# A change to a kernel

A Trainium2 kernel in Tile. Each change is traced through the code before it is run; then its result is given, and at the end why.

## The inputs

From the reference program:

~~~python
D_MODEL = 1024
BATCH = 1
SEQ = 512
DEPTH = 1
D_MIX = D_MODEL
D_CONV = D_MIX // 2
D_ATTN = D_MIX - D_CONV
CONV_WIDTH = 3
CONV_GROUPS = 8
HEAD_DIM = 64
V_DIM = 2 * HEAD_DIM
N_HEADS = D_ATTN // V_DIM
Q_WIDTH = N_HEADS * 2 * HEAD_DIM
D_IN = 3 * D_CONV + 2 * Q_WIDTH + N_HEADS * V_DIM
Q_BLOCK = 128
N_EXPERT_GROUPS = 4
EXPERTS_PER_GROUP = 8
TOP_K = 2
D_EXPERT = D_MODEL // 2
EPS = 1e-6
kernel_name = "hymba_conv_diffattn_hmoe_layer"
_drawn_inputs = setup_inputs
def setup_inputs(seed: int = 0) -> dict:
    key = jax.random.key(seed)
    ks = jax.random.split(key, 20)
    f32 = jnp.float32
    G, E, F = N_EXPERT_GROUPS, EXPERTS_PER_GROUP, D_EXPERT
    def nrm(k, shape, scale):
        return jax.random.normal(k, shape, f32) * scale
    return {
        "x": nrm(ks[0], (BATCH, SEQ, D_MODEL), 1.0),
        "attn_norm_g": 1.0 + nrm(ks[1], (DEPTH, D_MODEL), 0.02),
        "w_in": nrm(ks[2], (DEPTH, D_MODEL, D_IN), D_MODEL ** -0.5),
        "conv_w": nrm(ks[3], (DEPTH, CONV_WIDTH, D_CONV), CONV_WIDTH ** -0.5),
        "conv_out_g": 1.0 + nrm(ks[4], (DEPTH, D_CONV), 0.02),
        "q_norm_g": 1.0 + nrm(ks[5], (DEPTH, HEAD_DIM), 0.02),
        "k_norm_g": 1.0 + nrm(ks[6], (DEPTH, HEAD_DIM), 0.02),
        "lambda_q1": nrm(ks[7], (DEPTH, HEAD_DIM), 0.1),
        "lambda_k1": nrm(ks[8], (DEPTH, HEAD_DIM), 0.1),
        "lambda_q2": nrm(ks[9], (DEPTH, HEAD_DIM), 0.1),
        "lambda_k2": nrm(ks[10], (DEPTH, HEAD_DIM), 0.1),
        "attn_subln_g": 1.0 + nrm(ks[11], (DEPTH, V_DIM), 0.02),
        "w_out": nrm(ks[12], (DEPTH, D_MIX, D_MODEL), D_MIX ** -0.5),
        "ffn_norm_g": 1.0 + nrm(ks[13], (DEPTH, D_MODEL), 0.02),
        "w_router_group": nrm(ks[14], (DEPTH, D_MODEL, G), D_MODEL ** -0.5),
        "w_router_expert": nrm(ks[15], (DEPTH, D_MODEL, G * E), D_MODEL ** -0.5),
        "w_exp_gate": nrm(ks[16], (DEPTH, G, E, D_MODEL, F), D_MODEL ** -0.5),
        "w_exp_up": nrm(ks[17], (DEPTH, G, E, D_MODEL, F), D_MODEL ** -0.5),
        "w_exp_down": nrm(ks[18], (DEPTH, G, E, F, D_MODEL), F ** -0.5),
    }
def setup_inputs(seed=0):
    import zlib
    import numpy as np
    out = dict(_drawn_inputs(seed))
    spreads = {}
    factors = {'conv_out_g': 9.578,
     'q_norm_g': 2.965,
     'k_norm_g': 3.057,
     'lambda_q2': 4.067,
     'lambda_k2': 6.71,
     'attn_subln_g': 11.789,
     'lambda_q1': 8.0,
     'lambda_k1': 8.0,
     'ffn_norm_g': 5.679}
    for name, (base, spread) in spreads.items():
        noise = np.random.default_rng([zlib.crc32(name.encode()), seed]).standard_normal(out[name].shape)
        drawn = base * np.exp(spread * noise) if base else spread * noise
        out[name] = __import__('jax').numpy.asarray(drawn.astype(out[name].dtype))
    for name, factor in factors.items():
        out[name] = (out[name] * factor).astype(out[name].dtype)
    return out
~~~

## The kernel

This version passes the check below. Parts that the changes do not touch are left out, as marked.

~~~python
import math
from contextlib import ExitStack
import concourse.bass as bass
import concourse.tile as tile
from concourse import mybir
from concourse._compat import with_exitstack
F32 = mybir.dt.float32
F32R = mybir.dt.float32r
F16 = mybir.dt.float16
BF = mybir.dt.bfloat16
I32 = mybir.dt.int32
AF = mybir.ActivationFunctionType
OP = mybir.AluOpType
AX = mybir.AxisListType
P = 128
D = 1024
S = 512
NT = S // P
KD = D // P
NG = 4
NEG = 8
NE = NG * NEG
FE = 512
SLOTS = 64
NH = 4
HD = 64
EPS = 1e-6
# ... lines 28 to 34 stand in the diff
          ffn_norm_g, w_router_group, w_router_expert, w_exp_gate, w_exp_up, w_exp_down, out):
    nc = tc.nc
    V, A, T = nc.vector, nc.scalar, nc.tensor
    cons = ctx.enter_context(tc.tile_pool(name="cons", bufs=1))
    ring = ctx.enter_context(tc.tile_pool(name="ring", bufs=RING))
    ps_cm = tc.tile_pool(name="ps1", bufs=1, space=bass.MemoryType.PSUM)
    psum = ps_cm.__enter__()
    BANKS = {"A": 2, "K": 2, "S": 2, "T": 1, "O": 1}
    ctx.enter_context(tc.manual_schedule())
    def bank(tag, name, shape=(P, 512)):
        return psum.tile(list(shape), F32, name=name, tag=tag, bufs=BANKS[tag])
    def rtile(name, shape, dt=F32):
        return ring.tile(list(shape), dt, name=name, tag="w")
    def bc(ap, n):
        return ap.to_broadcast(n)
    c1_cm = tc.tile_pool(name="c1", bufs=1, reuse_waits="tile")
    c1 = c1_cm.__enter__()
    ws_cm = tc.tile_pool(name="ws", bufs=2, side="right", reuse_waits="tile")
    ws = ws_cm.__enter__()
    pt_cm = tc.tile_pool(name="pt", bufs=1, reuse_waits="tile")
    pt = pt_cm.__enter__()
    pq_cm = tc.tile_pool(name="pq", bufs=1, reuse_waits="tile")
    pq = pq_cm.__enter__()
    tiles = []
# ... lines 59 to 72 left out
    def load_w(n):
        while n_loaded[0] <= min(n, len(tiles) - 1):
# ... lines 75 to 77 left out
            raws[i] = ws.tile([P, nk, ncol], F32, name="raw", tag="raw", bufs=3)
            nc.sync.dma_start(raws[i], w[0].rearrange("(k p) f -> p k f", p=P)[:, k0:k0 + nk, c0:c0 + ncol])
    def split_w(i):
        if i < N_END:
            _, k0, nk, c0, ncol = tiles[i]
            his[i] = ws.tile([P, nk, ncol], F32R, name="whi", tag="whi")
            los[i] = ws.tile([P, nk, ncol], F32R, name="wlo", tag="wlo")
            A.activation(his[i], raws[i], AF.Copy)
            if i < 4:
                split_lo(i)
            else:
                add(chain(True), 0 if i < 12 else 2, split_lo, i, key=("lo", i))
    def split_lo(i):
        V.tensor_sub(los[i], raws.pop(i), his[i].bitcast(F32))
        load_w(i + 3)
    def split(hi, lo, raw):
        A.activation(hi, raw, AF.Copy)
        V.tensor_sub(lo, raw, hi.bitcast(F32))
    def mm3(o, lh, ll, rh, rl, start, stop):
        T.matmul(o, lh, rh, start=start, stop=False)
        T.matmul(o, lh, rl, start=False, stop=False)
        T.matmul(o, ll, rh, start=False, stop=stop)
    A.preload_act_table_set("natural_log_exp_and_others")
    y = cons.tile([P, NT, D], F32, name="y")
    xr = x[0].rearrange("(c p) d -> p c d", p=P)
    ga = pq.tile([8, P], F32, name="ga")
    nc.sync.dma_start(ga, attn_norm_g.rearrange("o (k p) -> (o k) p", p=P))
    for i in range(4):
        nc.sync.dma_start(y[:, :, 256 * i:256 * i + 256], xr[:, :, 256 * i:256 * i + 256])
        if i < 3:
            load_w(i)
    jp = pq.tile([P, P], I32, name="jp")
    nc.gpsimd.iota(jp, pattern=[[1, P]], base=0, channel_multiplier=-1)
    gst = pq.tile([27, P], F32, name="gst")
    G = nc.gpsimd
    G.dma_start(gst[0:4], conv_out_g.rearrange("o (k p) -> (o k) p", p=P))
    G.dma_start(gst[4:16], conv_w.rearrange("o w (k p) -> (o w k) p", p=P))
    G.dma_start(gst[16:17], attn_subln_g)
    for r, g in ((17, q_norm_g), (18, k_norm_g)):
# ... lines 117 to 124 stand in the diff
    wr = ring.tile([P, KD, NG + NE], F32, name="wr", tag="w")
    qk_raw = {b: rtile(f"qk{b}", [P, NT, 512]) for b in range(2)}
    G.dma_start(wr[:, :, 0:NG], w_router_group[0].rearrange("(k p) g -> p k g", p=P))
    G.dma_start(wr[:, :, NG:], w_router_expert[0].rearrange("(k p) g -> p k g", p=P))
# ... lines 129 to 134 stand in the diff
    G.iota(prio32, pattern=[[-1, NE]], base=NE, channel_multiplier=0, allow_small_or_imprecise_dtypes=True)
    eidx = cons.tile([P, NE], F32, name="eidx")
    G.iota(eidx, pattern=[[1, NE]], base=0, channel_multiplier=0,
           allow_small_or_imprecise_dtypes=True)
    idf = cons.tile([P, P], F32, name="idf")
    V.tensor_scalar(idf, jp, 0.0, None, op0=OP.is_equal)
    eps = cons.tile([P, 1], F32, name="eps")
    V.memset(eps, EPS)
    def rsqrt(dst, src, scale, pool, n, via=None):
        v = pool.tile([P, n], F32, name="rv", bufs=2)
        z = pool.tile([P, n], F32, name="rz", bufs=2)
        V.tensor_scalar(v, src, scale, EPS, op0=OP.mult, op1=OP.add)
        A.activation(z, v, AF.Ln)
        A.activation(z, z, AF.Exp, scale=-0.5)
        V.scalar_tensor_tensor(v, v, -0.5, z, op0=OP.mult, op1=OP.mult)
        V.tensor_mul(v, v, z)
        V.scalar_tensor_tensor(dst, v, 1.5, z, op0=OP.add, op1=OP.mult)
    tick = [0]
    chains = []
    def chain(first=False):
        c = {"items": [], "last": tick[0]}
        chains.insert(0 if first else len(chains), c)
# ... lines 157 to 159 left out
    def emit(c):
        c["items"].pop(0)[1]()
        c["last"] = tick[0]
    def drain(n):
        for c in list(chains):
            while n and c["items"] and tick[0] - c["last"] >= c["items"][0][0]:
# ... lines 166 to 169 left out
    def upto(key):
        for c in chains:
            while any(k == key for _, _, k in c["items"]):
# ... lines 173 to 181 left out
    def fill(n):
        for _ in range(n):
            if step(gen) == 0:
                return
    gT = cons.tile([P, 35], F32, name="gT")
    pg = bank("A", "pg")
    T.transpose(pg[:, 0:8], ga, idf[0:8, 0:8])
    V.tensor_copy(gT[:, 0:8], pg[:, 0:8])
    ssq = cons.tile([P, NT, 2], F32, name="ssq")
    rstd = cons.tile([P, NT], F32, name="rstd")
    xh = [rtile(f"xh{i}", [P, 4, S], F32R) for i in range(2)]
    xl = [rtile(f"xl{i}", [P, 4, S], F32R) for i in range(2)]
    def x_transposed(k):
        p = bank("SSTO"[k % 4], "pxt", (P, NT, P))
        for c in range(NT):
            T.transpose(p[:, c], y[:, c, k * P:(k + 1) * P], idf)
        p = p.rearrange("p a b -> p (a b)")
        h, l = xh[k // 4][:, k % 4], xl[k // 4][:, k % 4]
        A.activation(h, p, AF.Copy, scale=gT[:, k:k + 1])
        V.scalar_tensor_tensor(l, p, gT[:, k:k + 1], h.bitcast(F32), op0=OP.mult, op1=OP.subtract)
# ... lines 202 to 207 left out
    blk = pt.tile([P, P], F32, name="blk")
    tri = cons.tile([P, P], BF, name="tri")
    onesb = cons.tile([P, P], BF, name="onesb")
    wrg = c1.tile([P, KD, NG + NE], F32, name="wrg")
    g_sub = cons.tile([P, 1], F32, name="g_sub")
    g_q = cons.tile([P, 1], F32, name="g_q")
    nlam = cons.tile([P, 1], F32, name="nlam")
    le2 = cons.tile([P, 2], F32, name="le2")
    g_conv = gT[:, 8:12]
# ... lines 217 to 222 stand in the diff
        G.memset(onesb, 1.0)
        G.memset(onesf, 1.0)
        G.memset(blk, 0.0)
        G.memset(blk[0:HD, 0:HD], 1.0)
        G.memset(blk[HD:P, HD:P], 1.0)
    def consts_b():
        p = bank("T", "pg2")
        T.transpose(p[:, 0:27], gst, idf[0:27, 0:27])
        V.tensor_copy(gT[:, 8:35], p[:, 0:27])
        V.tensor_scalar(g_sub, gT[:, 24:25], 1.0 - LAM0, None, op0=OP.mult)
        V.tensor_scalar(g_q, gT[:, 25:26], HD ** -0.5, None, op0=OP.mult)
    def consts_c():
        lp = lt[:, :, 0]
        V.tensor_mul(lp, lt[:, :, 0], lt[:, :, 1])
        V.tensor_reduce(le2, lp, axis=AX.X, op=OP.add)
        A.activation(le2, le2, AF.Exp)
        V.tensor_sub(nlam, le2[:, 1:2], le2[:, 0:1])
        V.tensor_scalar(nlam, nlam, LAM0, None, op0=OP.subtract)
        V.tensor_mul(wrg, wr, bc(gT[:, 27:35, None], [P, KD, NG + NE]))
    def x_squares(c):
        scr = pq.tile([P, D], F32, name="scr")
        A.activation(scr, y[:, c], AF.Square, accum_out=ssq[:, c, 0:1])
    rb = pt.tile([P, S], F32, name="rb")
    r2b = pt.tile([P, S], F32, name="r2b")
# ... lines 247 to 250 left out
    def rows_diag():
        dg.append(pq.tile([P, NT, P], F32, name="dg"))
        V.tensor_tensor(dg[0], bc(idf[:, None, :], [P, NT, P]), bc(rstd[:, :, None], [P, NT, P]), op=OP.mult)
    def rows_bcast(tag):
        p = bank(tag, "prb", (P, NT, P))
        for c in range(NT):
            T.matmul(p[:, c], onesf, dg[0][:, c], start=True, stop=True)
        p = p.rearrange("p a b -> p (a b)")
        A.activation(rb, p, AF.Copy)
        A.activation(r2b, p, AF.Square)
    def evac_qk(b, p, c):
        q = qk_raw[b][:, c]
        A.activation(q, p, AF.Copy, scale=rstd[:, c:c + 1])
    def squares_qk(b, c):
        sq = pq.tile([P, 512], F32, name="sq", bufs=2)
        A.activation(sq, qk_raw[b][:, c], AF.Square)
        V.tensor_reduce(hs[:, b, c], sq.rearrange("p (h d) -> p h d", d=HD), axis=AX.X, op=OP.add)
# ... lines 268 to 271 left out
    def dup_qk(b, m):
        d = dups[b, m] = pq.tile([P, NT, 2, HD], F32, name="dup", bufs=2)
        src = qk_raw[b][:, :, m * HD:(m + 1) * HD]
        r = hs[:, b, :, m]
        for s, eng in enumerate((G, V)):
            eng.tensor_tensor(d[:, :, s], src, bc(r[:, :, None], [P, NT, HD]), op=OP.mult)
    banks_t = {}
    def trans_qk(b, m, tag):
        p = banks_t[b, m] = bank(tag, "pst", (P, NT, P))
        d = dups.pop((b, m))
        for c in range(NT):
            T.transpose(p[:, c], d[:, c].rearrange("p a b -> p (a b)"), idf)
    def stack_qk(b, m):
        if (b, 'h') not in stack:
            stack[b, 'h'] = [rtile(f"st{b}h{i}", [P, 4, S], F32R) for i in range(2)]
            if b:
                stack[b, 'l'] = [rtile(f"st{b}l{i}", [P, 4, S], F32R) for i in range(2)]
        p = banks_t.pop((b, m)).rearrange("p a b -> p (a b)")
        h = stack[b, 'h'][m // 4][:, m % 4]
        A.activation(h, p, AF.Copy, scale=g_k if b else g_q)
        if b:
            V.scalar_tensor_tensor(stack[b, 'l'][m // 4][:, m % 4], p, g_k, h.bitcast(F32), op0=OP.mult,
                                   op1=OP.subtract)
        else:
            V.scalar_tensor_tensor(h[HD:P], p[HD:P], g_q[HD:P], h[HD:P].bitcast(F32), op0=OP.mult,
                                   op1=OP.subtract)
    def evac_v(p, c):
        if c == 0:
            vt.append(rtile("v", [P, NT, 512]))
        if c % 2:
            V.tensor_scalar(vt[0][:, c], p, rstd[:, c:c + 1], None, op0=OP.mult)
        else:
            A.activation(vt[0][:, c], p, AF.Copy, scale=rstd[:, c:c + 1])
# ... lines 305 to 367 left out
        G.tensor_tensor(l, conv[e], h.bitcast(F32), op=OP.subtract)
# ... lines 369 to 372 left out
    def stream():
        i = 0
        for b in range(3):
            banks = four(b)
            for kk in range(4):
                upto(("lo", i))
                split_w(i + 1)
                for k in range(2):
                    kg = 2 * kk + k
                    for c in range(NT):
                        ts = slice(c * P, (c + 1) * P)
# ... lines 384 to 429 left out
        def out_tile(i, jj, o, first, last):
            for j in range(2):
# ... lines 432 to 434 left out
                for c in range(NT):
                    ts = slice(c * P, (c + 1) * P)
# ... lines 437 to 475 left out
    def softmax_a(h, i):
        n = (i + 1) * P
        s = att[h, i]
        nm = pc.tile([P, 2], F32, name="nm", bufs=2)
        l = pc.tile([P, 2], F32, name="l", bufs=2)
        pp = pc.tile([P, 2, S], F32, name="pp", bufs=2)
        for m in range(2):
            V.tensor_reduce(nm[:, m:m + 1], s[m][:, :n], axis=AX.X, op=OP.max, negate=True)
            A.activation(pp[:, m, :n], s[m][:, :n], AF.Exp, bias=nm[:, m:m + 1], accum_out=l[:, m:m + 1])
        att[h, i] = (pp, l)
    def softmax_b(h, i):
        n = (i + 1) * P
        pp, l = att[h, i]
        if i == 0:
            ho[h, 'c2'] = pc.tile([P, NT, 2], F32, name="hc", bufs=2)
            ho[h, 'c'] = ho[h, 'c2'][:, :, 0]
        rl = ho[h, 'c2'][:, i]
        V.reciprocal(rl, l)
        V.scalar_tensor_tensor(l[:, 1:2], l[:, 0:1], rl[:, 1:2], nlam, op0=OP.mult, op1=OP.mult)
        V.scalar_tensor_tensor(pp[:, 0, :n], pp[:, 1, :n], l[:, 1:2], pp[:, 0, :n], op0=OP.mult, op1=OP.add)
    def a_transposed(h, i):
        pp, _ = att[h, i]
        p = bank("T", "pat", (P, NT, P))
        for c in range(i + 1):
            T.transpose(p[:, c], pp[:, 0, c * P:(c + 1) * P], idf)
        aT = att[h, i] = pc.tile([P, NT, P], F32, name="aT")
        A.activation(aT[:, :i + 1], p[:, :i + 1], AF.Copy)
    def av(h, i):
        aT = att.pop((h, i))
        if i == 0:
            upto(("os", h - 1))
            ho[h] = bank("O", "pav", (P, NT, P))
            ho[h, 'r'] = pc.tile([P, NT], F32, name="ro", bufs=2)
        for c in range(i + 1):
            T.matmul(ho[h][:, i], aT[:, c], vt[0][:, c, h * P:(h + 1) * P], start=(c == 0), stop=(c == i))
    def o_squares(h, i):
        so = pc.tile([P, P], F32, name="so", bufs=2)
        A.activation(so, ho[h][:, i], AF.Square, scale=ho[h, 'c'][:, i:i + 1], accum_out=ho[h, 'r'][:, i:i + 1])
# ... lines 514 to 516 left out
    def o_scale(h):
        on = ho[h, 'n'] = pc.tile([P, NT, P], F32, name="on")
        V.tensor_mul(on, ho[h], bc(ho[h, 'r'][:, :, None], [P, NT, P]))
    def o_transposed(h):
        p = bank("T", "pot", (P, NT, P))
        for i in range(NT):
            T.transpose(p[:, i], ho[h, 'n'][:, i], idf)
        p = p.rearrange("p a b -> p (a b)")
        mhj, mlj = mixed(4 + h)
        A.activation(mhj, p, AF.Copy, scale=g_sub)
        V.scalar_tensor_tensor(mlj, p, g_sub, mhj.bitcast(F32), op0=OP.mult, op1=OP.subtract)
    oc = {}
    def after_av(h, i):
        if i == 0:
            oc[h] = chain()
        add(oc[h], 1, o_squares, h, i)
        if i == NT - 1:
            add(oc[h], 1, o_norm, h)
            add(oc[h], 3, o_scale, h, key=("os", h))
            add(oc[h], 2, o_transposed, h, key=("ot", h))
# ... lines 537 to 539 left out
    pc_cm = tc.tile_pool(name="pc", bufs=1, reuse_waits="tile")
# ... lines 541 to 553 left out
        prev = u
    a_transposed(*prev)
    fill(3)
    av(*prev)
    after_av(*prev)
    fill(18)
    flush()
    pc_cm.__exit__(None, None, None)
# ... lines 562 to 567 stand in the diff
        load_w(N_END + j)
        split(w1h[:, 2 * j:2 * j + 2], w1l[:, 2 * j:2 * j + 2], raws.pop(N_END + j))
    def h_add(c, half, p):
        ys = y[:, c, half * 512:(half + 1) * 512]
        V.tensor_add(ys, ys, p)
        sq = po.tile([P, 512], F32, name="hsq")
        A.activation(sq, ys, AF.Square, accum_out=ssq[:, c, half:half + 1])
    hT = {}
    prs = []
    rc = chain()
    def h_transposed(c, hf):
        if not prs:
            prs.append(bank("A", "pr", (P, NT, NG + NE)))
        p = bank("K", "pht", (P, 4, P))
        for j in range(4):
            k = 4 * hf + j
            T.transpose(p[:, j], y[:, c, k * P:(k + 1) * P], idf)
        hT[c, hf] = po.tile([P, 4, P], F32, name="hT", bufs=2)
        A.activation(hT[c, hf], p, AF.Copy)
    def router(c, hf):
        for j in range(4):
            k = 4 * hf + j
            T.matmul(prs[0][:, c], hT[c, hf][:, j], wrg[:, k], start=(c == 0 and k == 0),
                     stop=(c == NT - 1 and k == KD - 1), skip_group_check=True)
# ... lines 592 to 607 stand in the diff
        mat = (w_exp_gate, w_exp_up)[j % 2] if j < 4 else w_exp_down
        src = mat[0].rearrange("g e a b -> (g e) a b")
        src = src[e] if isinstance(e, int) else src[bass.ds(e, 1)].rearrange("o a b -> (o a) b")
# ... lines 611 to 618 stand in the diff
        i = slot[0] % (RING + MORE)
        slot[0] += 1
        t = rtile("we", [P, *shape]) if i < RING else moe.tile([P, *shape], F32, name="wm", tag=f"wm{i}")
        nc.sync.dma_start(t, src)
        return t
    def pump(limit):
        while loaded[0] < len(pieces) and loaded[0] - consumed[0] < limit:
# ... lines 626 to 634 stand in the diff
        n = rstd[:, c:c + 1]
        v = rtt("hv", 2, bufs=2)
        z = rtt("hz", 1, bufs=2)
        V.tensor_add(v[:, 0:1], ssq[:, c, 0:1], ssq[:, c, 1:2])
        yield
        V.tensor_scalar(v[:, 0:1], v[:, 0:1], 1.0 / D, EPS, op0=OP.mult, op1=OP.add)
        A.activation(z, v[:, 0:1], AF.Ln)
        A.activation(z, z, AF.Exp, scale=-0.5)
        yield
        V.scalar_tensor_tensor(v[:, 1:2], v[:, 0:1], -0.5, z, op0=OP.mult, op1=OP.mult)
        yield
        V.tensor_mul(v[:, 0:1], v[:, 1:2], z)
# ... lines 647 to 665 stand in the diff
    oh2 = rtt("oh2", NT, NE)
    ohm = rtt("ohm", NT, NE, dt=BF)
    rm = rtt("rm", NT, 6)
    def top1(w, v, mx, mp, prio):
        V.tensor_reduce(mx, v, axis=AX.X, op=OP.max)
        yield
        V.scalar_tensor_tensor(w, v, mx, prio, op0=OP.is_equal, op1=OP.mult)
        yield
        V.tensor_reduce(mp, w, axis=AX.X, op=OP.max)
        yield
    def route(c):
        m = [rm[:, c, i:i + 1] for i in range(6)]
        w4 = rtt("w4", NG, bufs=2)
        pen = rtt("pen", NG, bufs=2)
        w32 = rtt("w32", NE, bufs=2)
        d32 = rtt("d32", NE, bufs=2)
        lg = prs[0][:, c, 0:NG]
        yield from top1(w4, lg, m[0], m[1], prio4)
        V.tensor_scalar(pen, w4, m[1], 1.0, op0=OP.is_equal, op1=OP.subtract)
        yield
        V.scalar_tensor_tensor(d32.rearrange("p (g e) -> p g e", g=NG), bc(pen[:, :, None], [P, NG, NEG]), 3.0e38,
                               prs[0][:, c, NG:].rearrange("p (g e) -> p g e", g=NG), op0=OP.mult, op1=OP.add)
        yield
        yield from top1(w32, d32, m[2], m[3], prio32)
        V.tensor_scalar(oh1[:, c], w32, m[3], None, op0=OP.is_equal)
        yield
        V.scalar_tensor_tensor(d32, oh1[:, c], -3.0e38, d32, op0=OP.mult, op1=OP.add)
        yield
        yield from top1(w32, d32, m[4], m[5], prio32)
        V.scalar_tensor_tensor(ohm[:, c], w32, m[5], oh1[:, c], op0=OP.is_equal, op1=OP.add)
        yield
    pps = []
    def positions(c):
        if not pps:
# ... lines 700 to 736 stand in the diff
            yield
    def advance(g, n):
        for _ in range(n):
            next(g, 0)
    tails = [tail(c) for c in range(NT)]
    def out_rest(c, js):
        ts = slice(c * P, (c + 1) * P)
        for j in js:
            mhj, mlj = mixed(j)
            mm3(ob[1][c], mhj[:, ts], mlj[:, ts], w1h[:, j - 4], w1l[:, j - 4], False, j == KD - 1)
    out_rest(0, (4,))
    for c in range(NT):
        out_rest(c, (5,))
        if c:
            router(c - 1, 1)
            advance(tails[c - 1], 9)
        out_rest(c, (6, 7))
# ... lines 754 to 779 stand in the diff
    pump(RING + MORE)
    def gates():
        eg4 = rtt("eg4", NT, NG)
        V.tensor_sub(dg4, prs[0][:, :, 0:NG], bc(rm[:, :, 0, None], [P, NT, NG]))
        V.tensor_sub(m2, rm[:, :, 4], rm[:, :, 2])
        V.tensor_sub(oh2, ohm, oh1)
        V.tensor_mul(dg4, dg4, bc(rstd[:, :, None], [P, NT, NG]))
        V.tensor_mul(m2, m2, rstd)
# ... lines 788 to 791 left out
        gate = rtt("gate", NT)
        V.tensor_reduce(gate, eg4, axis=AX.X, op=OP.add)
        V.reciprocal(gate, gate)
        w12 = rtt("w12", 2, NT)
        V.tensor_scalar(w12[:, 0], e2, 1.0, None, op0=OP.add)
        V.reciprocal(w12[:, 0], w12[:, 0])
        V.tensor_mul(w12[:, 0], w12[:, 0], gate)
        V.tensor_mul(w12[:, 1], w12[:, 0], e2)
# ... lines 800 to 865 stand in the diff
            V.scalar_tensor_tensor(nt, cnt, float(SLOTS * j), nt, op0=OP.is_gt, op1=OP.add)
        V.tensor_copy(inc[:, 0], nt)
        a = 0
        for sh in (1, 2, 4, 8, 16):
            V.tensor_copy(inc[:, 1 - a, 0:sh], inc[:, a, 0:sh])
            V.tensor_add(inc[:, 1 - a, sh:], inc[:, a, sh:], inc[:, a, :NE - sh])
            a = 1 - a
        V.tensor_copy(tot, inc[:, a, NE - 1:NE])
        V.memset(it, 0.0)
        return inc[:, a]
    def lt_(name, *shape, dt=F32):
        return lp.tile([P] + list(shape), dt, name=name)
    oc = out[0].rearrange("(c p) d -> p c d", p=P)
    def overflow(inc):
        n = nc.values_load(tot[0:1, 0:1], min_val=0, max_val=NE)
        with tc.For_i(0, n, 1):
            le = lt_("le", NE)
            ei = lt_("ei", 1)
            eb = lt_("eb", 1)
            V.tensor_scalar(le, inc, it, None, op0=OP.is_le)
            V.tensor_reduce(ei, le, axis=AX.X, op=OP.add)
            V.tensor_mul(le, le, nt)
            V.tensor_reduce(eb, le, axis=AX.X, op=OP.add)
            V.tensor_sub(eb, it, eb)
            V.tensor_scalar(eb, eb, 1.0, float(SLOTS), op0=OP.add, op1=OP.mult)
            V.tensor_scalar(it, it, 1.0, None, op0=OP.add)
            eint = lt_("eint", 1, dt=I32)
            V.tensor_copy(eint, ei)
            dyn = nc.sync.value_load(eint[0:1, 0:1], min_val=0, max_val=NE - 1)
            w = [load_piece(dyn, j) for j in range(6)]
# ... lines 896 to 1044 stand in the diff
        'w_exp_gate', 'w_exp_up', 'w_exp_down']
_OUTS = [((1, 512, 1024), 'float32')]
def kernel(**inputs):
    import numpy as _np
    import concourse.bacc as _bacc
    import concourse.tile as _tile
    from concourse import mybir as _mybir
    from concourse.bass_utils import run_bass_kernel_spmd as _run
    nc = _bacc.Bacc("TRN2", target_bir_lowering=False, num_devices=1)
    arrays, args = {}, []
    for name in _INS:
# ... lines 1056 to 1059 left out
        args.append(nc.dram_tensor(f"in_{name}_dram", a.shape, _mybir.dt.from_np(a.dtype), kind="ExternalInput").ap())
    for i, (shape, dtype) in enumerate(_OUTS):
        dt = _mybir.dt.from_np(_np.dtype(dtype))
        args.append(nc.dram_tensor(f"out_{i}_dram", shape, dt, kind="ExternalOutput").ap())
# ... lines 1064 to 1068 left out
~~~

## The check

Each version is built for the chip and then run in the instruction-level simulator with its race detector on. The run must end, and the outputs must be finite and agree with the reference within bounds. A version can fail by a data race, a semaphore race, a deadlock, NaN or inf, wrong values, a read of memory that it has not written, or a refusal by the build. The simulator fills memory that was never written with NaN and refuses most reads of bytes that still belong to an earlier tile. Tile gives a tile its slot at its first write; tiles of one tag take their slots in the order in which the code first writes them, while other ready work may be reordered; a deadlock over slots is found when the kernel is built.

## Change 1, to the kernel above

~~~diff
--- before.py
+++ after.py
@@ -28,7 +28,8 @@
 LAM0 = 0.8 - 0.6 * math.exp(0.0)
 RING = 16
 MORE = 1
-UP = 4096.0
+NONE = 2047
+PAIRS = NE // 2
 @with_exitstack
 def layer(ctx: ExitStack, tc: tile.TileContext, x, attn_norm_g, w_in, conv_w, conv_out_g,
           q_norm_g, k_norm_g, lambda_q1, lambda_k1, lambda_q2, lambda_k2, attn_subln_g, w_out,
@@ -117,8 +118,6 @@
         for h in range(2):
             G.dma_start(gst[r:r + 1, h * HD:(h + 1) * HD], g)
     G.dma_start(gst[19:27], ffn_norm_g.rearrange("o (k p) -> (o k) p", p=P))
-    gf = cons.tile([P, KD], F32, name="gf")
-    G.dma_start(gf, ffn_norm_g.rearrange("o (p k) -> (o p) k", k=KD))
     lt = ring.tile([P, 2, 2, HD], F32, name="lt", tag="w")
     for i, l in enumerate((lambda_q1, lambda_k1, lambda_q2, lambda_k2)):
         G.dma_start(lt[:, i // 2, i % 2, :], bass.AP(tensor=l.tensor, offset=l.offset, ap=[[0, P], [1, HD]]))
@@ -129,6 +128,9 @@
     slots = cons.tile([P, SLOTS], F32, name="slots")
     G.iota(slots, pattern=[[1, SLOTS]], base=1, channel_multiplier=0,
            allow_small_or_imprecise_dtypes=True)
+    tokcol = cons.tile([P, NT], F32, name="tokcol")
+    G.iota(tokcol, pattern=[[P, NT]], base=-NONE, channel_multiplier=1, allow_small_or_imprecise_dtypes=True)
+    tok16 = cons.tile([P, NT], F16, name="tok16")
     prio4 = cons.tile([P, NG], F32, name="prio4")
     G.iota(prio4, pattern=[[-1, NG]], base=NG, channel_multiplier=0, allow_small_or_imprecise_dtypes=True)
     prio32 = cons.tile([P, NE], F32, name="prio32")
@@ -217,6 +219,7 @@
     g_cw = gT[:, 12:24]
     g_k = gT[:, 26:27]
     def consts_a():
+        V.tensor_copy(tok16, tokcol)
         V.tensor_scalar(idb, jp, 0.0, None, op0=OP.is_equal)
         V.tensor_scalar(maskb, jp, 0.0, -3.0e38, op0=OP.is_gt, op1=OP.mult)
         V.tensor_scalar(tri, jp, 0.0, None, op0=OP.is_gt)
@@ -562,6 +565,8 @@
     pt_cm.__exit__(None, None, None)
     po_cm = tc.tile_pool(name="po", bufs=1, reuse_waits="tile")
     po = po_cm.__enter__()
+    gfb = po.tile([P, D], F32, name="gfb")
+    A.dma_start(gfb, bass.AP(tensor=ffn_norm_g.tensor, offset=ffn_norm_g.offset, ap=[[0, P], [1, D]]))
     w1h = po.tile([P, 4, 512], F32R, name="w1h")
     w1l = po.tile([P, 4, 512], F32R, name="w1l")
     def split_rest(j):
@@ -592,16 +597,19 @@
     fill(1000)
     flush()
     ws_cm.__exit__(None, None, None)
-    hp = ctx.enter_context(tc.tile_pool(name="hp", bufs=1, side="right", reuse_waits="tile"))
-    hh = hp.tile([P, NT, KD, P], F32R, name="hh")
-    hl = hp.tile([P, NT, KD, P], F16, name="hl")
     kp = ctx.enter_context(tc.tile_pool(name="kp", bufs=1, side="right", reuse_waits="tile"))
     comb = kp.tile([P, NT, NE], F32, name="comb")
     posm = kp.tile([P, NT, NE], F32, name="posm")
     cnt = kp.tile([P, NE], F32, name="cnt")
     rt_cm = tc.tile_pool(name="rt", bufs=1, side="right", reuse_waits="tile")
     rt = rt_cm.__enter__()
-    pieces = [(e, j) for e in range(NE) for j in range(6)]
+    pieces = []
+    for q in range(PAIRS):
+        pieces += [(2 * q, j) for j in range(4)]
+        if q:
+            pieces += [(2 * q - 2 + h, 4 + j) for j in range(2) for h in range(2)]
+        pieces += [(2 * q + 1, j) for j in range(4)]
+    pieces += [(NE - 2 + h, 4 + j) for j in range(2) for h in range(2)]
     loaded, consumed, slot = [0], [0], [0]
     wt = {}
     def w_src(e, j):
@@ -611,8 +619,6 @@
         if j < 4:
             return src.rearrange("(p k) f -> p k f", k=KD)[:, 4 * (j // 2):4 * (j // 2) + 4], (4, 512)
         src = src.rearrange("(p k) f -> p k f", k=4)
-        if isinstance(e, int) and e == NE - 1:
-            return src[:, :, 512 * (j - 4):512 * (j - 4) + 512], (4, 512)
         return src[:, 2 * (j - 4):2 * (j - 4) + 2], (2, 1024)
     def load_piece(e, j):
         src, shape = w_src(e, j)
@@ -626,9 +632,9 @@
             wt[pieces[loaded[0]]] = load_piece(*pieces[loaded[0]])
             loaded[0] += 1
     pump(RING - 4)
-    r4 = cons.tile([P, NT], F32, name="r4")
-    gfu = cons.tile([P, KD], F32, name="gfu")
-    V.tensor_scalar(gfu, gf, 1.0 / UP, None, op0=OP.mult)
+    dram = ctx.enter_context(tc.tile_pool(name="dram", bufs=1, space=bass.MemoryType.DRAM))
+    hrow = dram.tile([S, D], F32, name="hrow")
+    crow = dram.tile([S, NE], F32, name="crow")
     def rtt(name, *shape, dt=F32, bufs=1):
         return rt.tile([P] + list(shape), dt, name=name, bufs=bufs)
     def h_norm(c):
@@ -647,19 +653,11 @@
         yield
         V.scalar_tensor_tensor(n, v[:, 0:1], 1.5, z, op0=OP.add, op1=OP.mult)
         yield
-        V.tensor_scalar(r4[:, c:c + 1], n, UP, None, op0=OP.mult)
-        yield
         t = po.tile([P, KD, P], F32, name="ht")
-        k = KD if c < NT - 1 else 4
-        A.activation(t, hsrc(c), AF.Copy, scale=r4[:, c:c + 1])
-        A.activation(hh[:, c], t, AF.Copy)
-        G.tensor_tensor(hl[:, c, 0:k], t[:, 0:k], hh[:, c, 0:k].bitcast(F32), op=OP.subtract)
-        yield
-    def hsrc(c):
-        return y[:, c].rearrange("p (q k) -> p k q", k=KD)
-    def h_low(c, k, n):
-        V.scalar_tensor_tensor(hl[:, c, k:k + n], hsrc(c)[:, k:k + n], r4[:, c:c + 1],
-                               hh[:, c, k:k + n].bitcast(F32), op0=OP.mult, op1=OP.subtract)
+        V.scalar_tensor_tensor(t, y[:, c].rearrange("p (q k) -> p k q", k=KD), n,
+                               gfb.rearrange("p (q k) -> p k q", k=KD), op0=OP.mult, op1=OP.mult)
+        A.dma_start(hrow[c * P:(c + 1) * P, :], t.rearrange("p k q -> p (k q)"))
+        yield
     dg4 = rtt("dg4", NT, NG)
     m2 = rtt("m2", NT)
     oh1 = rtt("oh1", NT, NE)
@@ -700,37 +698,11 @@
             pps.append(bank("A", "ppos", (P, NT + 1, NE)))
         for cc in range(c + 1):
             T.matmul(pps[0][:, c], tri if cc == c else onesb, ohm[:, cc], start=(cc == 0), stop=(cc == c))
-    ohr = [None]
-    ohf = [None]
-    def one_hot_tiles(pool, n=4):
-        ohr[0] = pool.tile([P, NT, n, SLOTS], F32R, name=f"oh{n}")
-        ohf[0] = pool.tile([P, NT, n, SLOTS], F16, name=f"ohf{n}")
-    def one_hot(pos, n, c):
-        V.tensor_tensor(ohr[0][:, c, 0:n], bc(slots[:, None, :], [P, n, SLOTS]),
-                        bc(pos[:, c, :, None], [P, n, SLOTS]), op=OP.is_equal)
-        A.activation(ohf[0][:, c, 0:n], ohr[0][:, c, 0:n].bitcast(F32), AF.Copy)
     def place(c):
         V.scalar_tensor_tensor(posm[:, c], pps[0][:, c], 1.0, ohm[:, c], op0=OP.add, op1=OP.mult)
-        one_hot(posm[:, :, 0:4], 4, c)
-    gb = []
-    def gather_part(ks, cs, n, first, last):
-        for k in ks:
-            for c in cs:
-                o = gb[k // 2][:, k % 2, :n * SLOTS]
-                T.matmul(o, hh[:, c, k], ohr[0][:, c, 0:n], start=(first and k % 2 == 0 and c == cs[0]), stop=False,
-                         skip_group_check=True)
-                T.matmul(o, hl[:, c, k], ohf[0][:, c, 0:n], start=False,
-                         stop=(last and k % 2 == 1 and c == cs[-1]), skip_group_check=True)
-    xg = [None]
-    def gather_out(k2, n):
-        g, m = xg[0], n * SLOTS
-        k = 2 * k2
-        A.activation(g[:, k, :m], gb[k2][:, 0, :m], AF.Copy, scale=gfu[:, k:k + 1])
-        V.tensor_scalar(g[:, k + 1, :m], gb[k2][:, 1, :m], gfu[:, k + 1:k + 2], None, op0=OP.mult)
-    one_hot_tiles(kp)
     def tail(c):
         gn, gr = h_norm(c), route(c)
-        for g in (gn, gr, gn, gr, gr, gr, gn, gr, gn, gr, gn, gr, gn, gr, gn, gr):
+        for g in (gn, gr, gn, gr, gr, gr, gn, gr, gn, gr, gn, gr, gn, gr):
             next(g)
             yield
         for _ in gr:
@@ -754,26 +726,18 @@
         h_add(c, 1, ob[1][c])
         if c < NT - 1:
             out_rest(c + 1, (4,))
-        else:
-            gb.extend(bank(t, "pxg", (P, 2, 4 * SLOTS)) for t in "SSTO")
-            gather_part(range(2), (0,), 4, True, False)
         h_transposed(c, 1)
         if c > 1:
             positions(c - 2)
             place(c - 2)
         if c:
             advance(tails[c - 1], 50)
-    gather_part(range(2, KD), (0,), 4, True, False)
     router(NT - 1, 1)
-    gather_part(range(KD), (1,), 4, False, False)
-    advance(tails[3], 6)
     positions(NT - 2)
     place(NT - 2)
-    gather_part(range(KD), (2,), 4, False, False)
     advance(tails[3], 50)
     positions(NT - 1)
     place(NT - 1)
-    h_low(3, 4, 4)
     po_cm.__exit__(None, None, None)
     c1_cm.__exit__(None, None, None)
     moe = ctx.enter_context(tc.tile_pool(name="moe", bufs=1, reuse_waits="tile"))
@@ -800,66 +764,99 @@
         V.tensor_mul(oh1, oh1, bc(w12[:, 0, :, None], [P, NT, NE]))
         V.tensor_mul(oh2, oh2, bc(w12[:, 1, :, None], [P, NT, NE]))
         V.tensor_add(comb, oh1, oh2)
-    def gather_k2(k2, n):
-        gb[k2] = bank("B", "pxg", (P, 2, 4 * SLOTS))
-        gather_part((2 * k2, 2 * k2 + 1), range(NT), n, True, True)
-        gather_out(k2, n)
-    def gate_up(w, es, p, ks):
-        for k in ks:
-            l = xg[0][:, k, es * SLOTS:(es + 1) * SLOTS]
-            T.matmul(p[0:SLOTS], l, w[2 * (k // 4)][:, k % 4], start=(k == 0), stop=(k == KD - 1))
-            T.matmul(p[SLOTS:P], l, w[2 * (k // 4) + 1][:, k % 4], start=(k == 0), stop=(k == KD - 1))
-    def activate(p):
-        t = moe.tile([P, FE], F32, name="act")
-        sil, act = t[SLOTS:P], t[0:SLOTS].rearrange("s (c q) -> s c q", c=4)
-        A.activation(sil, p[0:SLOTS], AF.Silu)
-        V.tensor_mul(act.rearrange("s c q -> s q c"), sil.rearrange("s (q c) -> s q c", c=4),
-                     p[SLOTS:P].rearrange("s (q c) -> s q c", c=4))
-        return act
-    def spread(es):
-        p = bank("A", "pst2", (SLOTS, NT, P))
+        A.dma_start(crow.rearrange("(c p) e -> p c e", p=P), comb)
+    HS = (slice(0, SLOTS), slice(SLOTS, P))
+    vcol = kp.tile([P, PAIRS], F32, name="vcol")
+    tokrow = kp.tile([P, S], F32, name="tokrow")
+    G.iota(tokrow, pattern=[[1, S]], base=-NONE, channel_multiplier=0, allow_small_or_imprecise_dtypes=True)
+    rows, cws = {}, {}
+    def one_hot(pos, n):
+        oh = moe.tile([P, NT, n, SLOTS], F16, name="oh", tag="oh")
+        V.tensor_tensor(oh, bc(slots[:, None, None, :], [P, NT, n, SLOTS]),
+                        bc(pos[:, :, :, None], [P, NT, n, SLOTS]), op=OP.is_equal)
+        return oh.rearrange("p c n s -> p c (n s)")
+    def index(oh, v, tag):
+        m = oh.shape[-1]
+        p = bank(tag, "pi", (P, 2))
         for c in range(NT):
-            T.transpose(p[:, c], ohr[0][:, c, es].bitcast(F32), idf)
-        s = moe.tile([P, NT, P], F32R, name="S", bufs=2)
-        A.activation(s[0:SLOTS], p, AF.Copy)
-        A.activation(s[SLOTS:P], p, AF.Copy)
-        return s
-    def down_t(act):
-        p = bank("A", "pat2", (P, 4, SLOTS))
+            T.matmul(p[0:m, 0:1], oh[:, c], tok16[:, c:c + 1], start=(c == 0), stop=(c == NT - 1))
+        i = moe.tile([P, 1], I32, name="idx", tag="idx", bufs=2)
+        V.tensor_scalar(i[0:m], p[0:m, 0:1], float(NONE), None, op0=OP.add)
+        V.tensor_copy(v, p[0:m, 0:1])
+        return i
+    def fetch(i, m):
+        x = moe.tile([P, KD, P], F32, name="xr", tag="xr", bufs=2)
+        w = moe.tile([P, NE], F32, name="cw", tag="cw", bufs=3)
+        fetch_rows(x, i, m)
+        return x, w
+    def fetch_rows(x, i, m):
+        G.indirect_dma_start(out=x[0:m].rearrange("p k q -> p (k q)"), out_offset=None, in_=hrow[:, :],
+                             in_offset=bass.IndirectOffsetOnAxis(ap=i[0:m, 0:1], axis=0),
+                             bounds_check=S - 1, oob_is_err=False)
+    def fetch_gates(w, i, m):
+        G.indirect_dma_start(out=w[0:m], out_offset=None, in_=crow[:, :],
+                             in_offset=bass.IndirectOffsetOnAxis(ap=i[0:m, 0:1], axis=0),
+                             bounds_check=S - 1, oob_is_err=False)
+    def prepare(q, tag="A"):
+        i = index(one_hot(posm[:, :, 2 * q:2 * q + 2], 2), vcol[:, q:q + 1], tag)
+        rows[q], cws[q] = fetch(i, P)
+        return i
+    def turned(x, m, tag="A"):
+        xt = moe.tile([P, KD, P], F32, name="xt", tag="xt", bufs=2)
+        for k2 in range(2):
+            p = bank(tag, "pxt2", (P, 4, P))
+            for j in range(4):
+                T.transpose(p[:, j, 0:m], x[0:m, 4 * k2 + j], idf[0:m, 0:m])
+            if k2:
+                V.tensor_copy(xt[:, 4 * k2:4 * k2 + 4, 0:m], p[:, :, 0:m])
+            else:
+                A.activation(xt[:, 4 * k2:4 * k2 + 4, 0:m], p[:, :, 0:m], AF.Copy)
+        return xt
+    def gate_up(w, x, h, p):
+        for k in range(KD):
+            l = x[:, k, HS[h]]
+            T.matmul(p[HS[1 - h]], l, w[2 * (k // 4)][:, k % 4], start=(k == 0), stop=(k == KD - 1))
+            T.matmul(p[HS[h]], l, w[2 * (k // 4) + 1][:, k % 4], start=(k == 0), stop=(k == KD - 1))
+    def activate(act, p, h, w):
+        t = moe.tile([P, FE], F32, name="sil", tag="sil")
+        A.activation(t[HS[h]], p[HS[1 - h]], AF.Silu)
+        V.scalar_tensor_tensor(act[HS[h]].rearrange("s (c q) -> s q c", c=4), t[HS[h]].rearrange("s (q c) -> s q c", c=4),
+                               w, p[HS[h]].rearrange("s (q c) -> s q c", c=4), op0=OP.mult, op1=OP.mult)
+    def down_t(act, m, tag="A"):
+        p = bank(tag, "pat2", (P, 4, P))
         for c in range(4):
-            T.transpose(p[:, c], act[:, c], idf[0:SLOTS, 0:SLOTS])
-        aT = moe.tile([P, 4, SLOTS], F32, name="aT2")
-        A.activation(aT, p, AF.Copy)
+            T.transpose(p[:, c, 0:m], act[0:m, c * P:(c + 1) * P], idf[0:m, 0:m])
+        aT = moe.tile([P, 4, P], F32, name="aT2", tag="aT2")
+        A.activation(aT[:, :, 0:m], p[:, :, 0:m], AF.Copy)
         return aT
-    def down(w, aT):
-        p = bank("A", "pdn")
+    def down(ws2, aT):
+        p = [bank("D", "pdn") for _ in range(2)]
         for c in range(4):
             for hf in range(2):
-                T.matmul(p[hf * SLOTS:(hf + 1) * SLOTS], aT[:, c],
-                         w[4 + c // 2][:, c % 2, hf * 512:(hf + 1) * 512], start=(c == 0), stop=(c == 3))
+                for h in range(len(ws2)):
+                    T.matmul(p[hf][HS[h]], aT[:, c, HS[h]], ws2[h][c // 2][:, c % 2, hf * 512:(hf + 1) * 512],
+                             start=(c == 0), stop=(c == 3))
         return p
-    def down_cols(wd, aT, n):
-        p = bank("A", "pdh", (P, n // 2))
-        for c in range(4):
-            for q in range(2):
-                T.matmul(p[q * SLOTS:(q + 1) * SLOTS], aT[:, c], wd[:, c, q * n // 2:(q + 1) * n // 2],
-                         start=(c == 0), stop=(c == 3))
-        return p
-    def r_tile():
-        return moe.tile([P, 2, 512], F32R, name="R", tag="R")
-    def down_split(p, r):
-        lo, hi = slice(0, SLOTS), slice(SLOTS, P)
-        for a, hf in ((lo, 0), (hi, 1)):
-            A.activation(r[a, hf], p[a], AF.Copy)
-        for a, b, hf in ((lo, hi, 0), (hi, lo, 1)):
-            V.tensor_sub(r[b, hf], p[a], r[a, hf].bitcast(F32))
-        return r
-    def combine(s, r, col, i):
-        c, half = i % NT, i // NT
-        p = bank("B", "pcb")
-        T.matmul(p, s[:, c], r[:, half], start=True, stop=True)
-        ys = y[:, c, half * 512:(half + 1) * 512]
-        V.scalar_tensor_tensor(ys, p, col[:, c:c + 1], ys, op0=OP.mult, op1=OP.add)
+    def down_split(p, m):
+        rh = moe.tile([P, 2, 512], F32R, name="rh", tag="rh", bufs=2)
+        rl = moe.tile([P, 2, 512], F32R, name="rl", tag="rl", bufs=2)
+        for hf in range(2):
+            A.activation(rh[0:m, hf], p[hf][0:m], AF.Copy)
+            V.tensor_sub(rl[0:m, hf], p[hf][0:m], rh[0:m, hf].bitcast(F32))
+        return rh, rl
+    def select(v, m):
+        s = moe.tile([P, S], F32R, name="sel", tag="sel", bufs=2)
+        V.tensor_scalar(s[0:m], tokrow[0:m], v, None, op0=OP.is_equal)
+        return s
+    def combine(parts, m, c, hf):
+        p = bank("C", "pcb")
+        ts = slice(c * P, (c + 1) * P)
+        last = len(parts) - 1
+        for n, (s, rh, rl) in enumerate(parts):
+            T.matmul(p, s[0:m, ts], rh[0:m, hf], start=(n == 0), stop=False)
+            T.matmul(p, s[0:m, ts], rl[0:m, hf], start=False, stop=(n == last))
+        ys = y[:, c, hf * 512:(hf + 1) * 512]
+        V.tensor_add(ys, ys, p)
     def overflow_count():
         V.tensor_scalar(nt, cnt, float(SLOTS), None, op0=OP.is_gt)
         for j in range(2, S // SLOTS):
@@ -896,149 +893,95 @@
             V.tensor_scalar(le, eidx, ei, None, op0=OP.is_equal)
             t32 = lt_("t32", NT, NE)
             pcol = lt_("pcol", NT)
-            ccol = lt_("ccol", NT)
             V.tensor_mul(t32, posm, bc(le[:, None, :], [P, NT, NE]))
             V.tensor_reduce(pcol, t32, axis=AX.X, op=OP.add)
             V.tensor_scalar(pcol, pcol, eb, None, op0=OP.subtract)
-            V.tensor_mul(t32, comb, bc(le[:, None, :], [P, NT, NE]))
-            V.tensor_reduce(ccol, t32, axis=AX.X, op=OP.add)
-            one_hot_tiles(lp, 1)
+            v = lt_("v", 1)
+            i = index(one_hot(pcol[:, :, None], 1), v[0:SLOTS], "A")
+            x, cw = fetch(i, SLOTS)
+            fetch_gates(cw, i, SLOTS)
+            wcol = lt_("wcol", 1)
+            V.tensor_mul(le[0:SLOTS], le[0:SLOTS], cw[0:SLOTS])
+            V.tensor_reduce(wcol[0:SLOTS], le[0:SLOTS], axis=AX.X, op=OP.add)
+            xt = turned(x, SLOTS)
+            p = bank("G", "pgu")
+            gate_up(w, xt, 0, p)
+            act = moe.tile([P, FE], F32, name="act", tag="act", bufs=2)
+            activate(act, p, 0, wcol[0:SLOTS])
+            r = down_split(down([w[4:6]], down_t(act, SLOTS)), SLOTS)
+            s = select(v[0:SLOTS], SLOTS)
             for c in range(NT):
-                one_hot(pcol[:, :, None], 1, c)
-            xg[0] = moe.tile([P, KD, SLOTS], F32, name="xg1", tag="R")
-            for k2 in range(KD // 2):
-                gather_k2(k2, 1)
-            p = bank("G", "pgu")
-            gate_up(w, 0, p, range(KD))
-            act = activate(p)
-            s = spread(0)
-            r = down_split(down(w, down_t(act)), r_tile())
-            for i in range(2 * NT):
-                combine(s, r, ccol, i)
+                for hf in range(2):
+                    combine([(s, *r)], SLOTS, c, hf)
             nc.sync.dma_start(oc, y)
-    xg[0] = moe.tile([P, KD, 4 * SLOTS], F32, name="xg")
-    for k2 in range(KD // 2):
-        gather_part((2 * k2, 2 * k2 + 1), (3,), 4, False, True)
-        gather_out(k2, 4)
+    for _ in range(2):
+        G.memset(moe.tile([P, KD, P], F32, name="xr", tag="xr", bufs=2), 0.0)
+    for _ in range(3):
+        G.memset(moe.tile([P, NE], F32, name="cw", tag="cw", bufs=3), 0.0)
+    i0 = prepare(0, "S")
     for cc in range(NT):
         T.matmul(pps[0][:, NT], onesb, ohm[:, cc], start=(cc == 0), stop=(cc == NT - 1))
     V.tensor_copy(cnt, pps[0][:, NT])
+    xts = {0: turned(rows.pop(0), P, "K")}
     gates()
-    w = [wt.pop((0, j)) for j in range(6)]
-    p = bank("K", "pgu")
-    gate_up(w, 0, p, range(KD))
-    act = activate(p)
-    consumed[0] += 4
-    pump(RING + MORE)
+    fetch_gates(cws[0], i0, P)
+    i1 = prepare(1, "S")
+    fetch_gates(cws[1], i1, P)
     ps_cm.__exit__(None, None, None)
     psum = ctx.enter_context(tc.tile_pool(name="ps2", bufs=2, space=bass.MemoryType.PSUM, reuse_waits="tile"))
-    BANKS = {"G": 2, "A": 3, "B": 3}
+    BANKS = {"G": 2, "A": 2, "D": 2, "C": 2}
     rt_cm.__exit__(None, None, None)
     lp = ctx.enter_context(tc.tile_pool(name="lp", bufs=1, side="right", reuse_waits="tile"))
     nt = lp.tile([P, NE], F32, name="nt")
     inc = lp.tile([P, 2, NE], F32, name="inc")
     tot = lp.tile([P, 1], I32, name="tot")
     it = lp.tile([P, 1], F32, name="it")
-    DIRECT = 16
-    todo = {}
-    def combines(e, a, b):
-        if e in todo:
-            for i in range(a, b):
-                combine(*todo[e], comb[:, :, e], i)
-            if b == 2 * NT:
-                todo.pop(e)
-    def next_batch(e):
-        one_hot_tiles(kp)
-        for c in range(NT):
-            one_hot(posm[:, :, e + 1:e + 5], 4, c)
     def used(n):
         consumed[0] += n
         pump(RING + MORE)
-    def down_all(w, aT, s, e):
-        p = down(w, aT)
-        used(2)
-        todo[e] = (s, down_split(p, r_tile()))
-    ss = {0: spread(0)}
-    ready = (0, w, act)
-    for e in range(1, NE):
-        es = e % 4
-        last = e == NE - 1
-        if es:
-            w = [wt.pop((e, j)) for j in range(6)]
-            p = bank("G", "pgu")
-        else:
-            xg[0] = moe.tile([P, KD, 4 * SLOTS], F32, name="xg")
-            gather_k2(0, 4)
-            gather_k2(1, 4)
-            aT = down_t(ready[2])
-            combines(e - 2, 4, 6)
-            gather_k2(2, 4)
-            combines(e - 2, 6, 8)
-            down_all(ready[1], aT, ss.pop(e - 1), e - 1)
-            ready = None
-            gather_k2(3, 4)
-            w = [wt.pop((e, j)) for j in range(6)]
-            p = bank("G", "pgu")
-        for k in range(KD):
-            gate_up(w, es, p, (k,))
-            if k == 0:
-                combines(e - 2, 4, 6)
-            elif k == 1:
-                if ready:
-                    aT = down_t(ready[2])
-                combines(e - 2, 6, 8)
-            elif k == 2:
-                if ready:
-                    down_all(ready[1], aT, ss.pop(e - 1), e - 1)
-            elif k == 3:
-                used(2)
-                ss[e] = spread(es)
-            elif k == 4:
-                if es == 3 and not last:
-                    next_batch(e)
-            if e <= DIRECT and k > 4:
-                combines(e - 1, *((0, 2), (2, 3), (3, 4))[k - 5])
-            elif last and k == 3:
-                combines(e - 1, 0, 5)
-            elif e > DIRECT and k > 2:
-                if not last:
-                    combines(e - 1, *((0, 2), (2, 3), (3, 4), (4, 5), (5, 5))[k - 3])
-        act = activate(p)
-        if e > DIRECT:
-            combines(e - 1, 5, 8)
-        used(2)
-        if e == 4:
+    acts, parts = {}, {}
+    def expert(e):
+        q, h = e // 2, e % 2
+        if not h:
+            acts[q] = moe.tile([P, FE], F32, name="act", tag="act", bufs=2)
+        p = bank("G", "pgu")
+        gate_up([wt.pop((e, j)) for j in range(4)], xts[q], h, p)
+        used(4)
+        activate(acts[q], p, h, cws[q][HS[h], e:e + 1])
+    def down_pair(q, aT):
+        p = down([[wt.pop((2 * q + h, 4 + j)) for j in range(2)] for h in range(2)], aT)
+        used(4)
+        parts[q] = (select(vcol[:, q:q + 1], P), *down_split(p, P))
+    def combine_all(qs):
+        for c in range(NT):
+            for hf in range(2):
+                combine([parts[q] for q in qs], P, c, hf)
+        for q in qs:
+            parts.pop(q)
+    for q in range(PAIRS):
+        expert(2 * q)
+        if q:
+            aT = down_t(acts.pop(q - 1), P)
+        if q + 1 < PAIRS:
+            xts[q + 1] = turned(rows.pop(q + 1), P)
+        if q + 2 < PAIRS:
+            i = prepare(q + 2)
+            fetch_gates(cws[q + 2], i, P)
+        if q:
+            down_pair(q - 1, aT)
+        expert(2 * q + 1)
+        if q == 1:
             inc = overflow_count()
-        ready = (e, w, act)
-        if DIRECT <= e < NE - 1 and es < 3:
-            combines(e - 1, 4, 8)
-            down_all(w, down_t(act), ss.pop(e), e)
-            ready = None
-    s = ss.pop(NE - 1)
-    aT = down_t(act)
-    pd = [down_cols(w[4 + i], aT, 512) for i in range(2)]
-    r = r_tile()
-    yt = moe.tile([P, NT, 512], F32, name="yt", tag="xg")
-    def last_split(i):
-        down_split(pd[i], r[:, i].rearrange("p (a b) -> p a b", a=2))
-    def last_combine(i, c):
-        p = bank("G" if c == 3 else "B", "pcb")
-        ys = y[:, c, 512 * i:512 * i + 512]
-        T.matmul(p, s[:, c], r[:, i], start=True, stop=True)
-        if c < 2 + i:
-            V.scalar_tensor_tensor(ys, p, comb[:, c, NE - 1:NE], ys, op0=OP.mult, op1=OP.add)
-        else:
-            t = yt[:, c - 2 if i == 0 else 2]
-            A.activation(t, p, AF.Copy, scale=comb[:, c, NE - 1:NE])
-            G.tensor_tensor(ys, ys, t, op=OP.add)
-        nc.sync.dma_start(oc[:, c, 512 * i:512 * i + 512], ys)
-    last_split(0)
-    for c in (0, 2, 1, 3):
-        last_combine(0, c)
-        if c == 0:
-            last_split(1)
-    for c in (0, 3, 1, 2):
-        last_combine(1, c)
+        if q and q % 2 == 0:
+            combine_all((q - 2, q - 1))
+        elif q == PAIRS - 1:
+            combine_all((q - 1,))
+    q = PAIRS - 1
+    down_pair(q, down_t(acts.pop(q), P))
+    for c in range(NT):
+        for hf in range(2):
+            combine([parts[q]], P, c, hf)
+            nc.sync.dma_start(oc[:, c, 512 * hf:512 * hf + 512], y[:, c, 512 * hf:512 * hf + 512])
     overflow(inc)
 _INS = ['x', 'attn_norm_g', 'w_in', 'conv_w', 'conv_out_g', 'q_norm_g', 'k_norm_g', 'lambda_q1', 'lambda_k1',
         'lambda_q2', 'lambda_k2', 'attn_subln_g', 'w_out', 'ffn_norm_g', 'w_router_group', 'w_router_expert',
~~~

### Trace

1. The diff, hunk by hunk.
 - Constants: `UP` goes; `NONE = 2047` and `PAIRS = 16` come.
 - cons: `gf` goes; `tokcol` [P,4] F32 and `tok16` F16 come. `consts_a` copies one to the other.
 - po: `gfb` [P,1024] F32, a partition-broadcast load on ACT's queue.
 - hp goes (`hh`, `hl`). `pieces` is reordered, and the special shape for expert 31 goes.
 - DRAM pool: `hrow` [512,1024] and `crow` [512,32]. `h_norm` now writes rows to `hrow`.
 - The one-hot gather matmuls, `gb`, `xg` and `advance(tails[3], 6)` go.
 - kp: `vcol`, `tokrow`. moe tags: oh, idx, xr, cw, xt, sil, act, aT2, rh, rl, sel.
 - The overflow body is rewritten around fetched rows.
 - ps2: G, A, D and C with 2 banks each. The main loop runs over 16 pairs.

2. Generator counts. `h_norm` now yields after the add, the Exp, the -0.5 product, `tensor_mul`, `n` and the DMA: 6. The new tuple in `tail` holds gn at places 1, 3, 7, 9, 11 and 13, also 6. `route` yields 3+1+1+3+1+1+3+1 = 14, and the tuple takes 8 of them. No StopIteration occurs, and the sixth gn step emits the `hrow` store.

3. Tail order. `router(NT - 1, 1)` precedes `advance(tails[3], 50)`. `positions(2)` needs `ohm[:, 0..2]`; tail 2 was advanced by 50 in trip c=3. `positions(3)` follows tail 3. The removed `advance(tails[3], 6)` guarded nothing else.

4. Layout of the rows. `t[p,k,q]` holds y at column q*8+k times n times `gfb` at the same column, so an `hrow` row is k-major. `fetch` reads it into `x` [P,8,128], and the transpose of `x[0:m, k]` puts q on partitions. The weights are read by `"(p k) f -> p k f"`, row p*8+k. Contraction indices agree.

5. Index arithmetic. `tokcol` runs from -2047 to -1536, and each integer is exact in fp16 below 2048. `slots` is 1..64 and `posm` is position+1, or 0 where the token is not chosen. A full slot sums to token-2047; adding 2047 gives 0..511. An empty slot gives 0, hence index 2047, beyond `bounds_check=S - 1` with `oob_is_err=False`: that row is skipped. Its `vcol` is 0, which `tokrow` never equals, so `select` gives a zero row.

6. Do skipped rows hold NaN? There are 1024 assignments over 32 experts with 64 slots each, so about half the rows are skipped. Before the first `prepare`, two xr tiles and three cw tiles are memset, which covers every slot of those tags. Later stale rows come from earlier pairs and are finite. NaN is closed by `G.memset(moe.tile([P, KD, P], F32, name="xr", tag="xr", bufs=2), 0.0)`.

7. Do those rows count as another tile's bytes? The memset is on separate tile objects, and `rows[0]` is a new one on the same slot. `T.transpose(p[:, j, 0:m], x[0:m, 4 * k2 + j], ...)` reads all 128 rows. The DMA names all of `x[0:m]` as its output, but moves only the in-bounds rows. If ownership goes by the instruction's declared output, the read is allowed; if it goes by bytes moved, a read of the skipped rows may be refused. The Trainium skill does not say how a skipped row is accounted. This stays open and is the main risk.

8. xr, cw and xt lifetimes. In trip q, `turned(rows.pop(q + 1))` precedes `prepare(q + 2)`; with 2 xr slots, q+2 takes the slot of q, already transposed in the previous trip. cw: q, q+1 and q+2 are live, 3 slots; q+2 takes that of q-1, last read by `expert(2q-1)`. xt: q+1 takes that of q-1. No cycle.

9. act, rh, rl and sel. `acts[q]` begins before `acts[q-1]` is popped: 2 slots. Parts 0 (q=1) and 1 (q=2) are combined at the end of q=2; 12 and 13 at q=14; 14 alone at q=15; 15 after the loop. At most two are live, and every pair is added once.

10. Weight ring. Load order is (0,0..3), (1,0..3), (2,0..3), (0,4),(1,4),(0,5),(1,5), (3,0..3). The loop uses expert 0, expert 1, expert 2, down pair 0, expert 3. The end is (30,4),(31,4),(30,5),(31,5), which `down_pair(15)` uses. All four pieces of an expert or pair lie inside the 17-deep window, and each use calls `used(4)`. 16*12 = 192 pieces = 32*6.

11. Expert halves. For h=0, gate lands in p[64:128] and up in p[0:64]; h=1 swaps them. `activate` puts Silu into `t[HS[h]]`, beside `p[HS[h]]`, `w` and `act[HS[h]]`. The VectorE operation has only one tensor from PSUM. Halves are different quadrants, so a `start=True` in one does not clear the other's bits, the zero region being bank by quadrants as the Trainium skill's PSUM page states. `down` uses the same halves. F-order q*4+c matches `"(p k) f -> p k f", k=4`.

12. Gates. `crow` is stored after `comb`, and `fetch_gates` follows `gates()`, both through tracked DRAM tiles. Column e of the fetched row is that token's weight. Multiplying before the down projection is equivalent.

13. PSUM. In ps1, `prepare(.., "S")` and `turned(.., "K")` use banks whose tiles `h_add` and `h_transposed` have finished with; A keeps pr and ppos. ps2 adds to 8 banks. Both D banks are released by `down_split` before the next pair.

14. Space. Old moe: 8192+8192+2048+4096+1024+4096 = 27648; with hp 24576, ohr and ohf 6144, and lp one-hots 1536, 59904. New moe: 8192+8192+384+1024+8+8192+4096+2048+2048+8192+8192+4096 = 54664; with kp's 2112, 56776. Smaller. Earlier, po at 30720 sits beside ws; the visible tiles of [P,2,512] make 28672, total 59392. The old phase with po 26624, hp 24576, kp 7296 and rt above 1.5 KiB exceeds that with the same cons, ring and c1. It fits.

15. Overflow body. `le` selects the expert, and `cw` times `le` reduces to its weight. m=64 is used consistently in `turned`, `gate_up`, `down_t`, `down_split` and `combine`. `pcol` of unchosen tokens is negative and matches no slot.

16. Operand legality. `one_hot` has three free dimensions, matching the three-dimensional patterns that the Trainium skill's VectorE operand page gives for `tensor_tensor`. The new matmul pairs are F16 with F16, F32 with F32, or F32R with F32R. Indirect DMAs are issued from GpSimd.

17. Weighing. Counts, slots, layouts and space close. The riskiest new access is the transpose over rows that the bounded fetch skipped. The memsets close it for NaN, and the DMA's declared output `x[0:m]` closes it if ownership goes by operand. If it goes by bytes moved, a stale read of the skipped rows may fail. The forecast is a pass, with that one doubt.

Verdict before the run: it passes the check (chance of passing: 57 in 100).

### Result

The version passed the check.

## Why change 1 passed

A near version deadlocked:

~~~text
DeadlockException: Deadlock detected!
Tile pi_2425 (needed by I-2426, InstMatmult from kernel.py::782) is waiting for a slot of tag 'A' of pool 'ps1' (bufs=2); all of that tag's slots are held by ppos_2280, pr_2017.
Tile we_2529 (needed by I-2530, InstDMACopy from kernel.py::628) is waiting for a slot of tag 'w' of pool 'ring' (bufs=16); all of that tag's slots are held by we_2122, we_2124, we_2126, we_2128, we_2130, we_2132, we_2134, we_2136, we_2138, we_2140, we_2142, we_2144, we_2400, we_2402, we_2404, we_2406.
If the tiles on a line above must be live at the same time, raise bufs= for their tag or give some of them another tag.
  line 1007, in kernel: with _tile.TileContext(nc) as tc:
~~~

From that version to this one:

~~~diff
--- before.py
+++ after.py
@@ -919,5 +919,5 @@
     for _ in range(3):
         G.memset(moe.tile([P, NE], F32, name="cw", tag="cw", bufs=3), 0.0)
-    i0 = prepare(0)
+    i0 = prepare(0, "S")
     for cc in range(NT):
         T.matmul(pps[0][:, NT], onesb, ohm[:, cc], start=(cc == 0), stop=(cc == NT - 1))
@@ -926,5 +926,5 @@
     gates()
     fetch_gates(cws[0], i0, P)
-    i1 = prepare(1)
+    i1 = prepare(1, "S")
     fetch_gates(cws[1], i1, P)
     ps_cm.__exit__(None, None, None)
~~~

The easiest place to break was the PSUM slot of the first index product. In `ps1`, `BANKS` gives tag "A" two slots, and both are live there: `pr` (`prs[0]`) is still read by `gates()` in `V.tensor_sub(dg4, prs[0][:, :, 0:NG], ...)`, and `ppos` (`pps[0]`) is still written by `T.matmul(pps[0][:, NT], ...)` and read by `V.tensor_copy(cnt, pps[0][:, NT])`. All of these come after `i0` in the code.

With `prepare(0)`, the default `tag="A"` makes `index` ask for a third "A" bank. The near version's message shows this: `pi_2425`, needed by a matmul, waits for tag 'A' of `ps1`, held by `ppos_2280` and `pr_2017`. The accesses that would free them stand behind that matmul, so the wait never ends. The `we_2529` line on the full ring is likely a consequence: the weights' readers come later still.

`i0 = prepare(0, "S")` takes the bank from a tag whose earlier tiles can be released. The rule, that a new tile waits until a slot of its tag is released, comes from the message. The build found the deadlock, so no program reached a chip.

The trace in hindsight. The forecast was right. Step 13 decided it: "A keeps `pr` and `ppos`", with `prepare(.., "S")` on another tag. That is the near version's fault. The last step ranked the skipped rows as riskier and did not name this line.

The recounts hold: 6 `h_norm` yields, 14 `route` yields, 192 pieces, 54664 and 56776 bytes, 8 banks in `ps2`.

Step 13's claim that the earlier "S" tiles are finished partly rests on left-out lines, since the tags of the `ob` banks are not printed. Step 14's `ws` size rests on visible tiles only.

In the simulator, transposing rows that the bounded fetch skipped was accepted. On a chip: not run.

To carry over. When a change moves a new PSUM tile ahead of existing reads, count the tag's slots at that point and list each holder's last access. If every holder's last access comes later in the code and, as under this kernel's `tc.manual_schedule()`, stands behind the new tile's first write, give the tile another tag, raise `bufs=` for its tag, or write it later.
